# A change to a kernel

A Trainium2 kernel in Tile for eight cores. Each change is traced through the code before it is run; then its result is given, and at the end why.

## The inputs

From the reference program:

~~~python
D_MODEL = 2048
BATCH = 1
SEQ = 256
DEPTH = 1
ATTN_WIDTH = D_MODEL // 2
RWKV_WIDTH = D_MODEL - ATTN_WIDTH
ATTN_HEAD_DIM = 64
ATTN_HEADS = ATTN_WIDTH // (2 * ATTN_HEAD_DIM)
RWKV_HEAD_SIZE = 64
RWKV_HEADS = RWKV_WIDTH // RWKV_HEAD_SIZE
DECAY_LORA = 64
ICLR_LORA = 64
GATE_LORA = 160
D_FF = 5632
Q_BLOCK = 128
LN_EPS = 1e-5
ATTN_NORM_EPS = 1e-5
GN_EPS = 64e-5
ATTN_COLS = 3 * ATTN_WIDTH
RWKV_COLS = 3 * RWKV_WIDTH + DECAY_LORA + ICLR_LORA + GATE_LORA
IN_COLS = ATTN_COLS + RWKV_COLS
kernel_name = "hymba_diffattn_rwkv7_macaron_deepnorm"
~~~

The reference program's inputs, by name, type and shape, before any split over the cores:

~~~text
x: bfloat16 [1, 256, 2048]
ffn1_w_gate: bfloat16 [1, 2048, 5632]
ffn1_w_up: bfloat16 [1, 2048, 5632]
ffn1_w_down: bfloat16 [1, 5632, 2048]
ln1_g: bfloat16 [1, 2048]
ln1_b: bfloat16 [1, 2048]
w_in: bfloat16 [1, 2048, 6432]
lambda_q1: bfloat16 [1, 64]
lambda_k1: bfloat16 [1, 64]
lambda_q2: bfloat16 [1, 64]
lambda_k2: bfloat16 [1, 64]
attn_norm_g: bfloat16 [1, 128]
rwkv_mu: bfloat16 [1, 3360]
rwkv_w0: bfloat16 [1, 1024]
rwkv_w2: bfloat16 [1, 64, 1024]
rwkv_a0: bfloat16 [1, 1024]
rwkv_a2: bfloat16 [1, 64, 1024]
rwkv_g2: bfloat16 [1, 160, 1024]
rwkv_k_k: bfloat16 [1, 1024]
rwkv_k_a: bfloat16 [1, 1024]
rwkv_r_k: bfloat16 [1, 16, 64]
rwkv_gn_g: bfloat16 [1, 1024]
rwkv_gn_b: bfloat16 [1, 1024]
w_out: bfloat16 [1, 2048, 2048]
ln2_g: bfloat16 [1, 2048]
ln2_b: bfloat16 [1, 2048]
ffn2_w_gate: bfloat16 [1, 2048, 5632]
ffn2_w_up: bfloat16 [1, 2048, 5632]
ffn2_w_down: bfloat16 [1, 5632, 2048]
ln3_g: bfloat16 [1, 2048]
ln3_b: bfloat16 [1, 2048]
~~~

## The kernel

This version passes the check below. Parts that the changes do not touch are left out, as marked.

~~~python
import numpy as np
import ml_dtypes
import concourse.bass as bass
from concourse import mybir
DEBUG = None
GROUPS = [list(range(8))]
BF = mybir.dt.bfloat16
F32 = mybir.dt.float32
ACTF = mybir.ActivationFunctionType
ALU = mybir.AluOpType
AX = mybir.AxisListType
ALPHA = 2.0 ** 0.25
LN_EPS = 1e-5
GN_EPS = 64e-5
ATTN_EPS = 1e-5
LAMBDA_INIT = 0.2
ALL = ("core_a", "core_b", "hbm")
def input_shard_spec():
    spec = {}
    for n in ("ffn1", "ffn2"):
        spec[n + "_w_gate"] = (None, None, ALL)
        spec[n + "_w_up"] = (None, None, ALL)
        spec[n + "_w_down"] = (None, ALL, None)
    for n in ("w0", "a0", "k_k", "k_a", "gn_g", "gn_b", "r_k"):
        spec["rwkv_" + n] = (None, ALL) if n != "r_k" else (None, ALL, None)
    for n in ("w2", "a2", "g2"):
        spec["rwkv_" + n] = (None, None, ALL)
    return spec
# ... lines 29 to 40 left out
    names, off, cols = {}, 0, []
# ... lines 42 to 46 left out
def _bias_table():
    t = np.zeros((8, 128, 384), np.float64)
    q = np.arange(128)
    k = np.arange(256)
    for h in range(8):
        slope = 2.0 ** (-(h + 1))
        for half, (lo, n) in enumerate(((0, 128), (128, 256))):
            dist = (q[:, None] + 128 * half) - k[None, :n]
            t[h, :, lo:lo + n] = np.where(dist >= 0, -8.0 * slope * dist, -1e30)
    return t.astype(ml_dtypes.bfloat16)
def kernel(tc, ins, outs):
    nc = tc.nc
    V, S, P, T, SY = nc.vector, nc.scalar, nc.gpsimd, nc.tensor, nc.sync
    pid = nc.sync.partition_id()
    out = outs[0]
    def nosync(later, earlier):
        tc.add_manual_dep(later.ins, earlier.ins.name,
                          mybir.DependencyInfo(mybir.DependencyClass.NoSync, mybir.DependencyReason.DATA),
                          reason="order in bank")
# ... lines 66 to 71 left out
    with ExitStack() as es:
        cp = es.enter_context(tc.sbuf_pool(name="const", bufs=1))
# ... lines 74 to 76 left out
        def psum(shape, dt=F32, tag="sm"):
            return pp.tile(shape, dt, name="ps_" + tag, tag=tag, bufs=2 if tag == "sm" else 3)
        HT = ("ffa", "ffb")
        xtok = [ap.tile([128, 2048], BF, name="y", tag="y", bufs=2) for _ in range(2)]
        idt = cp.tile([128, 128], BF, name="idt")
        nc.scalar.dma_start(out=idt[:], in_=cdram[:, 0:128])
        cst = cp.tile([128, carr.shape[1]], BF, name="cst")
        C = {k: cst[:, o:o + n] for k, (o, n) in names.items()}
        C["ident"] = idt[:]
        inflight = []
        def ld(dst, src, depth=3):
            d = SY.dma_start(out=dst, in_=src)
            if len(inflight) >= depth:
                tc.add_manual_dep(d.ins, inflight[-depth].ins.name,
                                  mybir.DependencyInfo(mybir.DependencyClass.Sync, mybir.DependencyReason.DATA),
                                  reason="few loads in flight")
            inflight.append(d)
        lq = cp.tile([128, 4, 64], BF, name="lq")
        for j, nm in enumerate(("lambda_q1", "lambda_k1", "lambda_q2", "lambda_k2")):
            nc.gpsimd.dma_start(out=lq[:, j, :], in_=ins[nm][0].partition_broadcast(128))
        def load_x(q):
            for h in range(2):
                SY.dma_start(out=xtok[h][:, q * 512:(q + 1) * 512],
                             in_=ins["x"][0, 128 * h:128 * h + 128, q * 512:(q + 1) * 512])
        def load_gu(n, hook=None):
            gu = []
            for kk in range(8):
                if hook and kk % 2 == 0:
                    hook(kk // 2)
                t = wp.tile([128, 2, 1408], BF, name="wgu", tag="wgu", bufs=8)
# ... lines 107 to 117 left out
        def load_dn(n):
            ld_ = ld if n == "ffn2" else (lambda o, i_: SY.dma_start(out=o, in_=i_))
            wd = [wp.tile([128, 2048], BF, name="wdn", tag="wdn", bufs=6) for _ in range(6)]
            for f in range(2):
                fs = slice(1024 * f, 1024 * f + 1024)
                for j in range(6):
                    if j > 0:
                        ld_(wd[j][:, fs], ins[n + "_w_down"][0, j * 128 - 64:j * 128 + 64, fs])
                    else:
                        ld_(wd[j][64:128, fs], ins[n + "_w_down"][0, 0:64, fs])
            return wd
        gu1 = load_gu("ffn1", load_x)
        lngb = []
        for n in (1,):
            t = cp.tile([128, 2, 256], BF, name=f"ln{n}")
            for j, s in enumerate("gb"):
                nc.gpsimd.dma_start(
                    out=t[:, j, :],
                    in_=ins[f"ln{n}_{s}"][0].rearrange("(c f) -> c f", c=8).unsqueeze(1).to_broadcast([8, 16, 256]))
            lngb.append(t)
        xown = cp.tile([128, 2, 256], BF, name="xown")
        for h in range(2):
            SY.dma_start(out=xown[:, h, :],
                         in_=ins["x"][0, bass.ds(pid * 16 + 128 * h, 16), :].rearrange("t (c f) -> c t f", c=8))
        prow = cp.tile([16, 128], BF, name="prow")
        V.memset(prow[:], 0.0)
        cols = {}
        def prows(names_, src, eng=nc.gpsimd):
            j = len(cols)
            for n_, nm in enumerate(names_):
                cols[nm] = j + n_
            eng.dma_start(out=prow[j:j + len(names_), 0:src.shape[-1]], in_=src)
        mu = ins["rwkv_mu"]
        prows(["mu_r", "mu_k", "mu_v"],
              mu[0, 0:3072].rearrange("(a f) -> a f", a=3)[:, bass.ds(pid * 128, 128)], SY)
        prows(["mu_wa", "mu_g0"], mu[0, 3072:3328].rearrange("(a f) -> a f", a=2))
        prows(["mu_g1"], mu[:, 3328:3360])
        prows(["w0"], ins["rwkv_w0"][:, :])
        prows(["a0"], ins["rwkv_a0"][:, :])
        prows(["k_k"], ins["rwkv_k_k"][:, :])
        prows(["k_a"], ins["rwkv_k_a"][:, :])
        prows(["r_k"], ins["rwkv_r_k"][:].rearrange("o h k -> o (h k)"))
        wd1 = load_dn("ffn1")
        biast = cp.tile([128, 384], BF, name="biast")
# ... lines 162 to 165 left out
        def load_cols(lst):
            for nm, base in lst:
                t = wp.tile([128, 16, 128], BF, name="w_" + nm)
                for e in range(4):
                    ld(t[:, 4 * e:4 * e + 4, :],
                       win[512 * e:512 * e + 512, bass.ds(pid * 128 + base, 128)].rearrange("(k p) f -> p k f", p=128))
                wcol[nm] = t
        load_cols((("k", 4096), ("r", 3072), ("v", 5120)))
        wl = wp.tile([128, 16, 288], BF, name="wl")
        for e in range(4):
            ld(wl[:, 4 * e:4 * e + 4, :], win[512 * e:512 * e + 512, 6144:6432].rearrange("(k p) f -> p k f", p=128))
        lora2 = cp.tile([128, 128], BF, name="lora2")
        SY.dma_start(out=lora2[0:64, :], in_=ins["rwkv_w2"][0])
        SY.dma_start(out=lora2[64:128, :], in_=ins["rwkv_a2"][0])
        g2a = cp.tile([128, 128], BF, name="g2a")
        g2b = cp.tile([32, 128], BF, name="g2b")
        SY.dma_start(out=g2a[:], in_=ins["rwkv_g2"][0, 0:128, :])
        SY.dma_start(out=g2b[:], in_=ins["rwkv_g2"][0, 128:160, :])
        gnb = cp.tile([128, 2, 128], BF, name="gnb")
        SY.dma_start(out=gnb[:, 0, :], in_=ins["rwkv_gn_g"][0].partition_broadcast(128))
        SY.dma_start(out=gnb[:, 1, :], in_=ins["rwkv_gn_b"][0].partition_broadcast(128))
        ang = cp.tile([128, 128], BF, name="ang")
        SY.dma_start(out=ang[:], in_=ins["attn_norm_g"][0].partition_broadcast(128))
        for n in (2, 3):
            t = cp.tile([128, 2, 256], BF, name=f"ln{n}")
            for j, s in enumerate("gb"):
                SY.dma_start(
                    out=t[:, j, :],
                    in_=ins[f"ln{n}_{s}"][0].rearrange("(c f) -> c f", c=8).unsqueeze(1).to_broadcast([8, 16, 256]))
            lngb.append(t)
        load_cols((("aq", 0), ("ak", 1024), ("av", 2048)))
        wo = []
        for j in range(2):
            t = wp.tile([128, 2048], BF, name=f"wo{j}")
            for e in range(2):
                ld(t[:, 1024 * e:1024 * e + 1024], ins["w_out"][0, bass.ds(pid * 128 + 1024 * j, 128), 1024 * e:1024 * e + 1024])
            wo.append(t)
        avg = cp.tile([128, 128], F32, name="avg")
        nc.scalar.dma_start(out=avg[:], in_=adram[:])
        gu2 = load_gu("ffn2")
        wd2 = load_dn("ffn2")
        xT = [ap.tile([128, 16, 128], BF, name="xT", tag="xall", bufs=2) for _ in range(2)]
        xe = [None, None]
        for q in range(4):
            for h in range(2):
                ps = psum([128, 4, 128], BF, "sm")
                for k in range(4):
                    T.transpose(ps[:, k, :], xtok[h][:, (q * 4 + k) * 128:(q * 4 + k + 1) * 128], C["ident"])
                xe[h] = (V.tensor_copy if h else S.copy)(xT[h][:, q * 4:(q + 1) * 4, :], ps[:])
        with tc.issue_after(xe[0].ins), tc.issue_after(xe[1].ins):
            lt = cp.tile([128, 2, 64], F32, name="lt")
            V.tensor_tensor(lt[:, 0, :], lq[:, 0, :], lq[:, 1, :], ALU.mult)
            V.tensor_tensor(lt[:, 1, :], lq[:, 2, :], lq[:, 3, :], ALU.mult)
            ls = cp.tile([128, 2], F32, name="ls")
            V.tensor_reduce(ls[:], lt[:], axis=AX.X, op=ALU.add)
            le = cp.tile([128, 2], F32, name="le")
            S.activation(le[:], ls[:], ACTF.Exp)
            nlam = cp.tile([128, 1], F32, name="nlam")
# ... lines 224 to 227 left out
        def evac(o, i_):
            evac_flip[0] ^= 1
            if evac_flip[0]:
                V_last[0] = V.tensor_copy(o, i_)
            else:
                S_last[0] = S.copy(o, i_)
# ... lines 234 to 257 left out
        def evac2(e, o, i_):
            if e:
                V.tensor_copy(o, i_)
            else:
                S.copy(o, i_)
        def new_acc(h):
            return [psum([128, 4, 128], F32, HT[h]) for _ in range(3)]
        def swiglu_h(acc):
            sil = ap.tile([128, 6, 128], F32, name="sil", tag="sil", bufs=1)
            hT = ap.tile([128, 6, 128], BF, name="hT", tag="hT", bufs=2)
            S.activation(sil[64:128, 0:4, :], acc[0][0:64, :, :], ACTF.Silu)
            S.activation(sil[0:64, 1:5, :], acc[0][64:128, :, :], ACTF.Silu)
            S.activation(sil[64:128, 4:6, :], acc[1][0:64, 0:2, :], ACTF.Silu)
            S.activation(sil[0:64, 5, :], acc[1][64:128, 0, :], ACTF.Silu)
            V.tensor_tensor(hT[64:128, 0, :], sil[64:128, 0, :], acc[1][64:128, 1, :], ALU.mult)
            V.tensor_tensor(hT[:, 1:3, :], sil[:, 1:3, :], acc[1][:, 2:4, :], ALU.mult)
            V.tensor_tensor(hT[:, 3:6, :], sil[:, 3:6, :], acc[2][:, 0:3, :], ALU.mult)
            return hT
        def down(hT, wd, hooks={}):
            y = ap.tile([128, 2048], BF, name="y", tag="y", bufs=2)
            for fc in range(4):
                ps = psum([128, 512], F32, "sm")
                after = hooks[fc]() if fc in hooks else None
                for j in range(6):
                    sl = slice(0, 128) if j > 0 else slice(64, 128)
                    m = T.matmul(ps[:], hT[sl, j, :], wd[j][sl, fc * 512:(fc + 1) * 512], start=(j == 0), stop=(j == 5))
                    if j == 0 and after is not None:
                        nosync(m, after)
                evac(y[:, fc * 512:(fc + 1) * 512], ps[:])
            return y
        def a2a(y, h):
            r = ap.tile([128, 8, 256], BF, name="rcv", tag="rcv", bufs=2)
            with tc.collective(replica_groups=GROUPS, shared_outs=[r[:]], sems=1, stream=f"half{h}") as cc:
                inc = cc.remote_dma_broadcast_einops(r[:], y[:], remote_sem=cc.sems[0],
                                                     rearrange="R (S t) (c f) -> S (c t) R f", sizes=dict(c=8, t=16))
                cc.wait_inc(cc.sems[0], inc, acquire=[r[:]])
            return r
        def ag(src, h, last=False):
            r = ap.tile([128, 8, 256], BF, name="xall", tag="xall", bufs=2)
            with tc.collective(replica_groups=GROUPS, shared_outs=[r[:]], sems=1, stream=f"half{h}") as cc:
                if last:
                    inc = cc.remote_dma_broadcast_einops(r[:], src[:], remote_sem=cc.sems[0],
                                                         repeat="R (c t) f -> S (R t) c f", sizes=dict(c=8, t=16))
                else:
                    inc = cc.remote_dma_broadcast_einops(r[:], src[:], remote_sem=cc.sems[0], repeat="R p f -> S p R f")
                cc.wait_inc(cc.sems[0], inc, acquire=[r[:]])
            return r
        def ln(r, res, coef, gb, tg, last=False):
            hh_ = HT.index(tg)
            box = {}
            def stage1():
                ps = psum([128, 256], F32, tg)
                T.matmul(ps[:], resw[coef][:], res[:], start=True, stop=False)
                for s in range(8):
                    m = T.matmul(ps[:], C["ident"], r[:, s, :], start=False, stop=(s == 7))
                st = ap.tile([128, 8], F32, name="st", tag="st", bufs=2)
                s2 = ap.tile([128, 1], F32, name="st2", tag="st2", bufs=2)
                junk = ap.tile([128, 256], BF, name="junk", tag="junk", bufs=1)
                V.tensor_reduce(st[:, 0:1], ps[:], axis=AX.X, op=ALU.add)
                S.activation(junk[:], ps[:], ACTF.Square, accum_out=s2[:])
                box.update(ps=ps, st=st, s2=s2)
                return m
            def stage2():
                st, ps = box["st"], box["ps"]
                ps2 = psum([128, 4], F32, tg)
                T.matmul(ps2[:, 0:3], avg[:], epst[coef][:], start=True, stop=False)
                T.matmul(ps2[:, 0:1], avg[:], st[:, 0:1], start=False, stop=False)
                T.matmul(ps2[:, 2:3], navg[:], st[:, 0:1], start=False, stop=False)
                m = T.matmul(ps2[:, 1:2], avg[:], box["s2"][:], start=False, stop=True)
                V.tensor_copy(st[:, 2:5], ps2[:, 0:3])
                V.scalar_tensor_tensor(st[:, 5:6], st[:, 2:3], st[:, 4:5], st[:, 3:4], ALU.mult, ALU.add)
                P.tensor_tensor(st[:, 6:7], st[:, 5:6], mhalf[:, 0:1], ALU.pow)
                z = ap.tile([128, 256], F32, name="z", tag="z", bufs=2)
                V.scalar_tensor_tensor(z[:], ps[:], st[:, 2:3], gb[:, 0, :], ALU.subtract, ALU.mult)
                xb = ap.tile([128, 256], BF, name="xb", tag="xb", bufs=2)
                V.scalar_tensor_tensor(xb[:], z[:], st[:, 6:7], gb[:, 1, :], ALU.mult, ALU.add)
                box.update(z=z, xb=xb)
                return m
            def stage3():
                st, z, xb = box["st"], box["z"], box["xb"]
                if last:
                    return ag(xb, hh_, True), None
                pst = psum([128, 2, 128], BF, tg)
                for j in range(2):
                    T.transpose(pst[:, j, :], xb[:, j * 128:(j + 1) * 128], C["ident"])
                xt = ap.tile([128, 256], BF, name="xt", tag="xt", bufs=2)
                S_last[0] = S.copy(xt[:], pst[:].rearrange("p a b -> p (a b)"))
                xa = ag(xt, hh_)
                rs = ap.tile([128, 256], F32, name="resid", tag="resid", bufs=4)
                V_last[0] = V.scalar_tensor_tensor(rs[:], z[:], st[:, 6:7], gb[:, 1, :], ALU.mult, ALU.add)
                return xa, rs
            return stage1, stage2, stage3
        def ln_all(*a, **k):
            s1, s2, s3 = ln(*a, **k)
            s1()
            s2()
            return s3()
        def xall_ap(xa, k):
            c, j = divmod(k, 2)
            return xa[:, :, j * 128 + c * 16:j * 128 + c * 16 + 16]
        mhalf = cp.tile([128, 2], F32, name="mhalf")
        resw, epst = {}, {}
        ident32 = cp.tile([128, 128], F32, name="ident32")
        navg = cp.tile([128, 128], F32, name="navg")
        resid = []
        with tc.issue_after(xe[0].ins), tc.issue_after(xe[1].ins):
            V.memset(mhalf[:], -0.5)
            V.tensor_copy(ident32[:], C["ident"])
            for cf_ in (0.5, 1.0):
                w = cp.tile([128, 128], F32, name=f"resw{cf_}")
                V.tensor_scalar(w[:], ident32[:], ALPHA / cf_, None, ALU.mult)
                resw[cf_] = w
                e = cp.tile([128, 3], F32, name=f"epst{cf_}")
# ... lines 371 to 373 left out
        acc = {0: new_acc(0), 1: new_acc(1)}
        rhs1 = lambda k, h: xT[h][:, k, :]
        for k in range(12):
            for h in range(2):
                gateup(rhs1, gu1, h, acc, (k,))
        gateup(rhs1, gu1, 0, acc, range(12, 16), True)
        gateup(rhs1, gu1, 1, acc, range(12, 14))
        mid1 = lambda: gateup(rhs1, gu1, 1, acc, range(14, 16), True)
        rA = a2a(down(swiglu_h(acc[0]), wd1, {2: mid1}), 0)
        with tc.issue_after(V_last[0].ins), tc.issue_after(S_last[0].ins):
            V.tensor_scalar(navg[:], avg[:], -1.0, None, ALU.mult)
            for h in range(2):
                t = ap.tile([128, 256], F32, name="resid", tag="resid", bufs=4)
                S.copy(t[:], xown[:, h, :])
                resid.append(t)
        hB = swiglu_h(acc[1])
        l1, l2, l3 = ln(rA, resid[0], 0.5, lngb[0], HT[0])
        yB = down(hB, wd1, {2: l1, 3: l2})
        xa0, res0 = l3()
        rB = a2a(yB, 1)
        last_evac = [V_last[0], S_last[0]]
        hold = ExitStack()
# ... lines 396 to 399 left out
        prm = cp.tile([128, 16], F32, name="prm")
        V.tensor_copy(prm[:], pst_[:])
        pc = lambda nm, n=128: prm[0:n, cols[nm]:cols[nm] + 1]
        drv = cp.tile([128, 4], F32, name="drv")
        V.tensor_scalar(drv[:, 0:1], pc("w0"), 0.5, None, ALU.mult)
        V.tensor_scalar(drv[:, 1:2], pc("a0"), 0.5, None, ALU.mult)
        V.tensor_scalar(drv[:, 2:3], pc("k_a"), 0.5, None, ALU.mult)
        V.tensor_scalar(drv[:, 3:4], pc("k_a"), -0.5, 1.0, ALU.mult, ALU.add)
        w0h, a0h, kah, omka = (drv[:, j:j + 1] for j in range(4))
        ang8 = cp.tile([128, 128], F32, name="ang8")
        V.tensor_scalar(ang8[:], ang[:], 1.0 - LAMBDA_INIT, None, ALU.mult)
        hold.close()
        lraw = ap.tile([128, 3, 257], F32, name="lraw")
        raw = ap.tile([128, 3, 257], F32, name="raw")
        V.memset(lraw[:, :, 0:1], 0.0)
        V.memset(raw[:, :, 0:1], 0.0)
        qk = ap.tile([128, 2, 256], BF, name="qk")
        vat = ap.tile([128, 2, 128], BF, name="vat")
        KBZs = [ap.tile([128, 2, 2, 128], BF, name=f"KBZ{h}") for h in range(2)]
        for t in KBZs:
            P.memset(t[:], 0.0)
        Z0 = ap.tile([128, 128], BF, name="zst", tag="zst", bufs=3)
        V.memset(Z0[:], 0.0)
        state = [Z0]
        hook_dep = [None]
        def mm16(xa, o, w_of):
            for k in range(16):
                m = T.matmul(o.rearrange("p (r t) -> p r t", t=16), w_of(k), xall_ap(xa, k), start=(k == 0), stop=(k == 15))
                if k == 0 and hook_dep[0] is not None:
                    nosync(m, hook_dep[0])
                    hook_dep[0] = None
        def proj_rw(h, xa, hooks=()):
            tsl = slice(1 + 128 * h, 129 + 128 * h)
            b0 = psum([128, 3, 128], F32, HT[h])
            b1 = psum([128, 3, 128], F32, HT[h])
            hooks = list(hooks)
            for j, nm in enumerate("krv"):
                if hooks and j != 1:
                    hook_dep[0] = hooks.pop(0)()
                mm16(xa, b1[:, j, :], lambda k: wcol[nm][:, k, :])
            S.copy(raw[:, :, tsl], b1[:])
            for j, (lo, n) in enumerate(((0, 128), (128, 128), (256, 32))):
                mm16(xa, b0[0:n, j, :], lambda k: wl[:, k, lo:lo + n])
            V.tensor_copy(lraw[:, 0:2, tsl], b0[:, 0:2, :])
            V.tensor_copy(lraw[0:32, 2, tsl], b0[0:32, 2, :])
        def proj_at(h, xa):
            b2 = psum([128, 3, 128], F32)
            mm16(xa, b2[:, 0, :], lambda k: wcol["aq"][:, k, :])
            mm16(xa, b2[:, 1, :], lambda k: wcol["ak"][:, k, :])
            mm16(xa, b2[:, 2, :], lambda k: wcol["av"][:, k, :])
            S.copy(qk[:, :, 128 * h:128 * h + 128], b2[:, 0:2, :])
            vT = ap.tile([128, 128], BF, name="vT", tag="vT", bufs=1)
            V.tensor_copy(vT[:], b2[:, 2, :])
            pv = psum([128, 128], BF)
            T.transpose(pv[:], vT[:], C["ident"])
            S.copy(vat[:, h, :], pv[:])
        def attn(h):
            nk = 128 * (h + 1)
            boff = 0 if h == 0 else 128
            es_ = ap.tile([128, 2, 256], F32, name="es", tag="es", bufs=1)
            sm = ap.tile([128, 8], F32, name="asm", tag="asm", bufs=2)
            for m in range(2):
                ps = psum([128, 256], F32)
                sl = slice(64 * m, 64 * m + 64)
                T.matmul(ps[:, 0:nk], qk[sl, 0, 128 * h:128 * h + 128], qk[sl, 1, 0:nk], start=True, stop=False)
                T.matmul(ps[:, 0:nk], C["ident"], biast[:, boff:boff + nk], start=False, stop=True)
                V.tensor_reduce(sm[:, m:m + 1], ps[:, 0:nk], axis=AX.X, op=ALU.max)
                V.tensor_scalar(sm[:, 2 + m:3 + m], sm[:, m:m + 1], -0.125, None, ALU.mult)
                S.activation(es_[:, m, 0:nk], ps[:, 0:nk], ACTF.Exp, bias=sm[:, 2 + m:3 + m], scale=0.125,
                             accum_out=sm[:, 4 + m:5 + m])
            V.reciprocal(sm[:, 6:8], sm[:, 4:6])
            V.tensor_tensor(sm[:, 7:8], sm[:, 7:8], nlam[:], ALU.mult)
            pb = ap.tile([128, 256], BF, name="pb", tag="pb", bufs=1)
            V.tensor_scalar(es_[:, 1, 0:nk], es_[:, 1, 0:nk], sm[:, 7:8], None, ALU.mult)
            V.scalar_tensor_tensor(pb[:, 0:nk], es_[:, 0, 0:nk], sm[:, 6:7], es_[:, 1, 0:nk], ALU.mult, ALU.add)
            pst = psum([128, 2, 128], BF)
            pT = ap.tile([128, 2, 128], BF, name="pT", tag="pT", bufs=1)
            for j in range(h + 1):
                T.transpose(pst[:, j, :], pb[:, j * 128:(j + 1) * 128], C["ident"])
            S.copy(pT[:, 0:h + 1, :], pst[:, 0:h + 1, :])
            po = psum([128, 128], F32)
            for j in range(h + 1):
                T.matmul(po[:], pT[:, j, :], vat[:, j, :], start=(j == 0), stop=(j == h))
            sq = ap.tile([128, 128], F32, name="asq", tag="asq", bufs=1)
            sn = ap.tile([128, 4], F32, name="asn", tag="asn", bufs=2)
            V.tensor_scalar(sq[:], po[:], 2.0 ** 70, -(2.0 ** 70), ALU.min, ALU.max)
            S.activation(sq[:], sq[:], ACTF.Square, scale=2.0 ** -32, accum_out=sn[:, 0:1])
            V.tensor_scalar(sn[:, 1:2], sn[:, 0:1], 1.0 / 128, ATTN_EPS * 2.0 ** -64, ALU.mult, ALU.add)
            V.tensor_scalar(sn[:, 3:4], sn[:, 0:1], 2.0 ** 64, 2.0 ** -32, ALU.is_lt, ALU.mult)
            P.tensor_tensor(sn[:, 2:3], sn[:, 1:2], mhalf[:, 0:1], ALU.pow)
            V.tensor_tensor(sn[:, 2:3], sn[:, 2:3], sn[:, 3:4], ALU.mult)
            ob = ap.tile([128, 128], BF, name="aob", tag="aob", bufs=1)
            V.scalar_tensor_tensor(ob[:], po[:], sn[:, 2:3], ang8[:], ALU.mult, ALU.mult)
            pst2 = psum([128, 128], BF)
            T.transpose(pst2[:], ob[:], C["ident"])
            oT = ap.tile([128, 128], BF, name="oT", tag="oTa", bufs=2)
            S.copy(oT[:], pst2[:])
            return oT, ob
        psum_ = psum
        bc2 = lambda nm: C[nm].unsqueeze(1).to_broadcast([128, 2, C[nm].shape[1]])
        def rwkv(h):
            tmp = lambda shape, dt, nm, bufs=2: ap.tile(shape, dt, name=nm, tag="rw_" + nm, bufs=bufs)
            psum = lambda shape, dt: psum_(shape, dt, HT[h])
            KBZ = KBZs[h]
            cur = slice(1 + 128 * h, 129 + 128 * h)
            prv = slice(128 * h, 128 + 128 * h)
            ld = tmp([128, 3, 128], F32, "ld", 1)
            V.tensor_tensor(ld[:, 0:2, :], lraw[:, 0:2, prv], lraw[:, 0:2, cur], ALU.subtract)
            V.tensor_tensor(ld[0:32, 2, :], lraw[0:32, 2, prv], lraw[0:32, 2, cur], ALU.subtract)
            lsb = tmp([128, 128], BF, "lsb")
            lsg = tmp([128, 2, 128], F32, "lsg", 1)
            ls0 = tmp([128, 128], F32, "ls0", 1)
            V.scalar_tensor_tensor(ls0[:], ld[:, 0, :], pc("mu_wa"), lraw[:, 0, cur], ALU.mult, ALU.add)
            V.scalar_tensor_tensor(lsg[:, 0, :], ld[:, 1, :], pc("mu_g0"), lraw[:, 1, cur], ALU.mult, ALU.add)
            V.scalar_tensor_tensor(lsg[0:32, 1, :], ld[0:32, 2, :], pc("mu_g1", 32), lraw[0:32, 2, cur], ALU.mult, ALU.add)
            S.activation(lsb[0:64, :], ls0[0:64, :], ACTF.Tanh)
            V.tensor_copy(lsb[64:128, :], ls0[64:128, :])
            sg = tmp([128, 2, 128], BF, "sg")
            S.activation(lsg[:, 0, :], lsg[:, 0, :], ACTF.Tanh, scale=0.5)
            S.activation(lsg[0:32, 1, :], lsg[0:32, 1, :], ACTF.Tanh, scale=0.5)
            V.tensor_scalar(sg[:, 0, :], lsg[:, 0, :], 0.5, 0.5, ALU.mult, ALU.add)
            V.tensor_scalar(sg[0:32, 1, :], lsg[0:32, 1, :], 0.5, 0.5, ALU.mult, ALU.add)
            d = tmp([128, 3, 128], F32, "d", 1)
            V.tensor_tensor(d[:], raw[:, :, prv], raw[:, :, cur], ALU.subtract)
            krv = tmp([128, 3, 128], F32, "krv", 1)
            for j, nm in enumerate(("mu_k", "mu_r", "mu_v")):
                V.scalar_tensor_tensor(krv[:, j, :], d[:, j, :], pc(nm), raw[:, j, cur], ALU.mult, ALU.add)
            kf, rf, vf = (krv[:, j, :] for j in range(3))
            vb = tmp([128, 128], BF, "vb")
            S.copy(vb[:], vf)
            pw = psum([128, 128], F32)
            T.matmul(pw[:], lora2[0:64, :], lsb[0:64, :], start=True, stop=True)
            pa = psum([128, 128], F32)
            T.matmul(pa[:], lora2[64:128, :], lsb[64:128, :], start=True, stop=True)
            thw = tmp([128, 128], F32, "thw", 1)
            S.activation(thw[:], pw[:], ACTF.Tanh, bias=w0h, scale=0.5)
            tha = tmp([128, 128], F32, "tha")
            S.activation(tha[:], pa[:], ACTF.Tanh, bias=a0h, scale=0.5)
            lw = tmp([128, 128], F32, "lw", 1)
            cf = -0.5 * float(np.exp(-0.5))
            V.tensor_scalar(lw[:], thw[:], cf, cf, ALU.mult, ALU.add)
            cum = tmp([128, 128], F32, "cum", 1)
            V.tensor_tensor_scan(cum[:], C["reset"], lw[:], 0.0, ALU.mult, ALU.add)
            Pt = tmp([128, 2, 65], F32, "Pt")
            V.memset(Pt[:, :, 0:1], 1.0)
            S.activation(Pt[:, :, 1:65], cum[:].rearrange("p (c t) -> p c t", c=2), ACTF.Exp)
            iP = tmp([128, 128], F32, "iP")
            S.activation(iP[:], cum[:], ACTF.Exp, scale=-1.0)
            kk = tmp([128, 128], F32, "kk")
            V.tensor_scalar(kk[:], kf, pc("k_k"), None, ALU.mult)
            kk2 = tmp([128, 128], BF, "kk2", 1)
            S.activation(kk2[:], kk[:], ACTF.Square)
            pn = psum([128, 2], F32)
            T.matmul(pn[:], kk2[:], C["blkind"], start=True, stop=True)
            rt = tmp([128, 4], F32, "rt")
            V.tensor_scalar(rt[:, 0:2], pn[:], 1e-24, None, ALU.max)
# ... lines 556 to 558 left out
            rn = psum([128, 128], F32)
            T.matmul(rn[:], rtb[:].rearrange("p h k -> p (h k)"), ident32[:], start=True, stop=True)
            V.tensor_tensor(kk[:], kk[:], rn[:], ALU.mult)
            km = tmp([128, 128], F32, "km")
            V.tensor_scalar(km[:], tha[:], kah, omka, ALU.mult, ALU.add)
            V.tensor_tensor(km[:], km[:], kf, ALU.mult)
            bt = tmp([128, 128], F32, "bt")
            V.tensor_scalar(bt[:], tha[:], 0.5, 0.5, ALU.mult, ALU.add)
            V.tensor_tensor(bt[:], bt[:], kk[:], ALU.mult)
            AR = tmp([128, 2, 128], BF, "AR")
            c2 = lambda a: a.rearrange("p (c t) -> p c t", c=2)
            V.tensor_tensor(c2(AR[:, 0, :]), c2(kk[:]), Pt[:, :, 0:64], ALU.mult)
            V.tensor_tensor(c2(AR[:, 1, :]), c2(rf), Pt[:, :, 1:65], ALU.mult)
            Kt = tmp([128, 128], BF, "Kt")
            V.tensor_tensor(Kt[:], km[:], iP[:], ALU.mult)
            Bt = tmp([128, 128], BF, "Bt")
            V.tensor_tensor(Bt[:], bt[:], iP[:], ALU.mult)
            rk = tmp([128, 128], BF, "rk")
            V.scalar_tensor_tensor(rk[:], rf, pc("r_k"), km[:], ALU.mult, ALU.mult)
            KM = tmp([128, 2, 2, 128], BF, "KM")
            BX = tmp([128, 2, 3, 128], BF, "BX")
            BM = BX
            hs = lambda hh: slice(64 * hh, 64 * hh + 64)
            arv = lambda hh: AR[hs(hh), :, :].rearrange("p a t -> p (a t)")
            for hh in range(2):
                psb = psum([128, 384], F32)
                T.matmul(psb[:, 0:256], Bt[hs(hh), :], arv(hh), start=True, stop=True)
                T.matmul(psb[:, 256:384], AR[hs(hh), 0, :], Bt[hs(hh), :], start=True, stop=True)
                V.tensor_tensor(BX[:, hh, :, :].rearrange("p a t -> p (a t)"), psb[:], C["maskbx"], ALU.mult)
            for hh in range(2):
                psk = psum([128, 256], F32)
                T.matmul(psk[:], Kt[hs(hh), :], arv(hh), start=True, stop=True)
                V.tensor_tensor(KM[:, hh, :, :].rearrange("p a t -> p (a t)"), psk[:], C["maskk"], ALU.mult)
            V_ = tmp([128, 128], BF, "Vt")
            W = tmp([128, 2, 2, 64], BF, "W", 3)
            pst = psum([128, 4, 128], BF)
            for j, a in enumerate((Kt[:], Bt[:], vb[:], AR[:, 0, :])):
                T.transpose(pst[:, j, :], a, C["ident"])
            S.copy(V_[:], pst[:, 2, :])
            S.copy(W[:, :, 0, :], pst[:, 3, :].rearrange("p (h k) -> p h k", h=2))
            for c in range(2):
                rs_ = slice(64 * c, 64 * c + 64)
                S.copy(KBZ[rs_, c, :, :], pst[rs_, 0:2, :])
            pl = psum([128, 2, 64], F32)
            for hh in range(2):
                T.matmul(pl[:, hh, :], KM[:, hh, 0, :], V_[:, hs(hh)], start=True, stop=True)
            S.copy(W[:, :, 1, :], pl[:])
            X = [BX[:, hh, 2, :] for hh in range(2)]
            XT = [BM[:, hh, 0, :] for hh in range(2)]
            U0 = tmp([128, 128], BF, "U0")
            WA = tmp([128, 128], BF, "WA")
            for st_ in range(6):
                last = st_ == 5
                pq = None
                if not last:
                    pq = psum([128, 2, 2, 128], F32)
                    sq = tmp([128, 2, 2, 128], BF, "sq")
                    nX, nXT = [], []
                    for hh in range(2):
                        if st_ < 4:
                            T.matmul(pq[:, hh, 0, :], XT[hh], X[hh], start=True, stop=True)
                        T.matmul(pq[:, hh, 1, :], X[hh], XT[hh], start=True, stop=True)
                        o = slice(0 if st_ < 4 else 1, 2)
                        evac2(hh, sq[:, hh, o, :], pq[:, hh, o, :])
                        nX.append(sq[:, hh, 0, :])
                        nXT.append(sq[:, hh, 1, :])
                pw_ = psum([128, 2, 2, 64], F32)
                for hh in range(2):
# ... lines 627 to 630 left out
                if last:
                    S.copy(WA[:].rearrange("p (h k) -> p h k", h=2), pw_[:, :, 0, :])
                    V.tensor_scalar(U0[:].rearrange("p (h k) -> p h k", h=2), pw_[:, :, 1, :], -1.0, None, ALU.mult)
                else:
                    Wn = tmp([128, 2, 2, 64], BF, "W", 3)
                    evac2(st_ % 2, Wn[:], pw_[:])
                    W = Wn
                    X, XT = nX, nXT
            QT = tmp([128, 128], BF, "QT")
            psq = psum([128, 128], F32)
            for hh in range(2):
                T.matmul(psq[hs(hh), :], WA[:, hs(hh)], BM[:, hh, 1, :], start=True, stop=True)
            V.tensor_tensor(QT[:], AR[:, 1, :], psq[:], ALU.subtract)
            GT = tmp([128, 2, 128], BF, "GT")
            psg = psum([128, 2, 128], F32)
            for c in range(2):
                T.matmul(psg[:, c, :], WA[:], KBZ[:, c, 1, :], start=True, stop=True)
            V.tensor_tensor(GT[:], bc2("ident"), psg[:], ALU.subtract)
            zs = [state[0]]
            for c in range(2):
                psz = psum([128, 128], F32)
                T.matmul(psz[:], KBZ[:, c, 0, :], V_[:], start=True, stop=False)
                T.matmul(psz[:], KBZ[:, c, 1, :], U0[:], start=False, stop=False)
                T.matmul(psz[:], GT[:, c, :], zs[c][:], start=False, stop=True)
                zn = ap.tile([128, 128], BF, name="zst", tag="zst", bufs=3)
                V.scalar_tensor_tensor(zn[:], psz[:], Pt[:, c, 64:65], C["blkones"], ALU.mult, ALU.mult)
                zs.append(zn)
            state[0] = zs[2]
            yst = tmp([128, 2, 16], F32, "yst")
            yn = tmp([128, 128], F32, "yn", 1)
            py = psum([128, 128], F32)
            m0 = None
            for hh in range(2):
                m = T.matmul(py[:, hs(hh)], KM[:, hh, 1, :], V_[:, hs(hh)], start=(hh == 0), stop=False, skip_group_check=True)
                if hh:
                    nosync(m, m0)
                else:
                    m0 = m
                m = T.matmul(py[:, hs(hh)], BM[:, hh, 1, :], U0[:, hs(hh)], start=False, stop=False, skip_group_check=True)
                nosync(m, m0)
            for c in range(2):
                cs = slice(64 * c, 64 * c + 64)
                T.matmul(py[cs, :], QT[:, cs], zs[c][:], start=False, stop=True, skip_group_check=True)
            for hh in range(2):
                V.bn_stats(yst[:, hh, 0:6], py[:, hs(hh)])
                V.bn_aggr(yst[:, hh, 6:8], yst[:, hh, 0:6])
            V.tensor_scalar(yst[:, :, 8:9], yst[:, :, 7:8], GN_EPS, None, ALU.add)
            P.tensor_tensor(yst[:, :, 9:10], yst[:, :, 8:9], mhalf[:].unsqueeze(2), ALU.pow)
            for hh in range(2):
                V.tensor_scalar(yn[:, hs(hh)], py[:, hs(hh)], yst[:, hh, 6:7], yst[:, hh, 9:10], ALU.subtract, ALU.mult)
            V.tensor_tensor(yn[:], yn[:], gnb[:, 0, :], ALU.mult)
            V.tensor_tensor(yn[:], yn[:], gnb[:, 1, :], ALU.add)
            pbn = psum([128, 2], F32)
            T.matmul(pbn[:], rk[:], C["blkind"], start=True, stop=True)
            bon = tmp([128, 2], F32, "bon", 1)
            V.tensor_copy(bon[:], pbn[:])
            for hh in range(2):
                V.scalar_tensor_tensor(yn[:, hs(hh)], V_[:, hs(hh)], bon[:, hh:hh + 1], yn[:, hs(hh)], ALU.mult, ALU.add)
            pg = psum([128, 128], F32)
            T.matmul(pg[:], sg[:, 0, :], g2a[:], start=True, stop=False)
            T.matmul(pg[:], sg[0:32, 1, :], g2b[:], start=False, stop=True)
            ob = tmp([128, 128], BF, "ob", 1)
            V.tensor_tensor(ob[:], yn[:], pg[:], ALU.mult)
            pst2 = psum([128, 128], BF)
            T.transpose(pst2[:], ob[:], C["ident"])
            oT = ap.tile([128, 128], BF, name="oTr", tag="oTr", bufs=2)
            S.copy(oT[:], pst2[:])
            return oT, ob
        def wout(oa, orw):
            y = ap.tile([128, 2048], BF, name="y", tag="y", bufs=2)
            for fc in range(4):
                ps = psum([128, 512], F32, "sm")
                T.matmul(ps[:], oa[:], wo[0][:, fc * 512:(fc + 1) * 512], start=True, stop=False)
                T.matmul(ps[:], orw[:], wo[1][:, fc * 512:(fc + 1) * 512], start=False, stop=True)
                evac(y[:, fc * 512:(fc + 1) * 512], ps[:])
            return y
        dbg = DEBUG
        obs = [None, None]
        x2 = []
        def dump(h, oba, obr):
            if dbg in ("attn", "rwkv"):
                o = oba if dbg == "attn" else obr
                nc.sync.dma_start(out=out[0, 128 * h:128 * h + 128, 0:128], in_=o[:])
        m1, m2, m3 = ln(rB, resid[1], 0.5, lngb[0], HT[1])
        proj_rw(0, xa0)
        m1()
        m2()
        xa1, res1 = m3()
        xas = [xa0, xa1]
        oTr0, obr0 = rwkv(0)
        proj_at(0, xa0)
        oTa0, oba0 = attn(0)
        proj_rw(1, xa1)
        proj_at(1, xa1)
        x2.append(ln_all(a2a(wout(oTa0, oTr0), 0), res0, 1.0, lngb[1], HT[0]))
        oTr1, obr1 = rwkv(1)
        oTa1, oba1 = attn(1)
        x2.append(ln_all(a2a(wout(oTa1, oTr1), 1), res1, 1.0, lngb[1], HT[1]))
        dump(0, oba0, obr0)
        dump(1, oba1, obr1)
        rhs2 = lambda k, h: xall_ap(x2[h][0], k)
        fin = []
        acc2 = {h: new_acc(h) for h in range(2)}
        gateup(rhs2, gu2, 0, acc2, range(12))
        gateup(rhs2, gu2, 0, acc2, range(12, 16), True)
        gateup(rhs2, gu2, 1, acc2, range(14))
        mid2 = lambda: gateup(rhs2, gu2, 1, acc2, range(14, 16), True)
        rA = a2a(down(swiglu_h(acc2[0]), wd2, {2: mid2}), 0)
        fin.append(ln_all(rA, x2[0][1], 0.5, lngb[2], HT[0], last=True)[0])
        rB = a2a(down(swiglu_h(acc2[1]), wd2), 1)
        fin.append(ln_all(rB, x2[1][1], 0.5, lngb[2], HT[1], last=True)[0])
        if dbg in ("x1", "x2"):
            src = xas if dbg == "x1" else [x2[0][0], x2[1][0]]
            for h in range(2):
                nc.sync.dma_start(out=out[0, 128 * h:128 * h + 128, :], in_=src[h][:].rearrange("p r f -> p (r f)"))
        if dbg is None:
            for h in range(2):
                for e, eng in enumerate((nc.sync, nc.scalar)):
                    es_ = slice(64 * e, 64 * e + 64)
                    eng.dma_start(out=out[0, 128 * h + 64 * e:128 * h + 64 * e + 64, :],
                                  in_=fin[h][es_, :, :].rearrange("p c f -> p (c f)"))
~~~

## The check

Each version is built for the chip and then run in the instruction-level simulator with its race detector on. The run must end, and the outputs must be finite and agree with the reference within bounds. A version can fail by a data race, a semaphore race, a deadlock, NaN or inf, wrong values, a read of memory that it has not written, or a refusal by the build. The simulator fills memory that was never written with NaN and refuses most reads of bytes that still belong to an earlier tile. Tile gives a tile its slot at its first write; tiles of one tag take their slots in the order in which the code first writes them, while other ready work may be reordered; a deadlock over slots is found when the kernel is built.

## Change 1, to the kernel above

~~~diff
--- before.py
+++ after.py
@@ -170,10 +170,10 @@
                     ld(t[:, 4 * e:4 * e + 4, :],
                        win[512 * e:512 * e + 512, bass.ds(pid * 128 + base, 128)].rearrange("(k p) f -> p k f", p=128))
                 wcol[nm] = t
-        load_cols((("k", 4096), ("r", 3072), ("v", 5120)))
         wl = wp.tile([128, 16, 288], BF, name="wl")
         for e in range(4):
             ld(wl[:, 4 * e:4 * e + 4, :], win[512 * e:512 * e + 512, 6144:6432].rearrange("(k p) f -> p k f", p=128))
+        load_cols((("k", 4096), ("r", 3072), ("v", 5120)))
         lora2 = cp.tile([128, 128], BF, name="lora2")
         SY.dma_start(out=lora2[0:64, :], in_=ins["rwkv_w2"][0])
         SY.dma_start(out=lora2[64:128, :], in_=ins["rwkv_a2"][0])
@@ -401,6 +401,9 @@
         V.tensor_copy(prm[:], pst_[:])
         pc = lambda nm, n=128: prm[0:n, cols[nm]:cols[nm] + 1]
         drv = cp.tile([128, 4], F32, name="drv")
+        omu = cp.tile([128, 16], F32, name="omu")
+        V.tensor_scalar(omu[:], prm[:], -1.0, 1.0, ALU.mult, ALU.add)
+        om = lambda nm, n=128: omu[0:n, cols[nm]:cols[nm] + 1]
         V.tensor_scalar(drv[:, 0:1], pc("w0"), 0.5, None, ALU.mult)
         V.tensor_scalar(drv[:, 1:2], pc("a0"), 0.5, None, ALU.mult)
         V.tensor_scalar(drv[:, 2:3], pc("k_a"), 0.5, None, ALU.mult)
@@ -408,6 +411,10 @@
         w0h, a0h, kah, omka = (drv[:, j:j + 1] for j in range(4))
         ang8 = cp.tile([128, 128], F32, name="ang8")
         V.tensor_scalar(ang8[:], ang[:], 1.0 - LAMBDA_INIT, None, ALU.mult)
+        half = cp.tile([128, 1], F32, name="half")
+        V.memset(half[:], 0.5)
+        warm = cp.tile([128, 1], F32, name="warm")
+        S.activation(warm[:], drv[:, 0:1], ACTF.Exp, scale=0.0)
         hold.close()
         lraw = ap.tile([128, 3, 257], F32, name="lraw")
         raw = ap.tile([128, 3, 257], F32, name="raw")
@@ -433,17 +440,25 @@
             b0 = psum([128, 3, 128], F32, HT[h])
             b1 = psum([128, 3, 128], F32, HT[h])
             hooks = list(hooks)
+            def hook():
+                if hooks:
+                    hook_dep[0] = hooks.pop(0)()
+            for j, (lo, n) in enumerate(((0, 128), (128, 128), (256, 32))):
+                mm16(xa, b0[0:n, j, :], lambda k: wl[:, k, lo:lo + n])
+            lt1 = ap.tile([128, 3, 128], F32, name="lt1", tag="lt1", bufs=1)
+            V.tensor_copy(lraw[:, :, tsl], b0[:])
+            for j, (nm, n) in enumerate((("mu_wa", 128), ("mu_g0", 128), ("mu_g1", 32))):
+                S.activation(lt1[0:n, j, :], b0[0:n, j, :], ACTF.Identity, scale=om(nm, n))
+            kt1 = ap.tile([128, 3, 128], F32, name="kt1", tag="kt1", bufs=1)
             for j, nm in enumerate("krv"):
-                if hooks and j != 1:
-                    hook_dep[0] = hooks.pop(0)()
+                hook()
                 mm16(xa, b1[:, j, :], lambda k: wcol[nm][:, k, :])
             S.copy(raw[:, :, tsl], b1[:])
-            for j, (lo, n) in enumerate(((0, 128), (128, 128), (256, 32))):
-                mm16(xa, b0[0:n, j, :], lambda k: wl[:, k, lo:lo + n])
-            V.tensor_copy(lraw[:, 0:2, tsl], b0[:, 0:2, :])
-            V.tensor_copy(lraw[0:32, 2, tsl], b0[0:32, 2, :])
+            for j, nm in enumerate(("mu_k", "mu_r", "mu_v")):
+                S.activation(kt1[:, j, :], b1[:, j, :], ACTF.Identity, scale=om(nm))
+            return lt1, kt1
         def proj_at(h, xa):
-            b2 = psum([128, 3, 128], F32)
+            b2 = psum([128, 3, 128], F32, "sm" if h == 0 else HT[1])
             mm16(xa, b2[:, 0, :], lambda k: wcol["aq"][:, k, :])
             mm16(xa, b2[:, 1, :], lambda k: wcol["ak"][:, k, :])
             mm16(xa, b2[:, 2, :], lambda k: wcol["av"][:, k, :])
@@ -497,43 +512,32 @@
             return oT, ob
         psum_ = psum
         bc2 = lambda nm: C[nm].unsqueeze(1).to_broadcast([128, 2, C[nm].shape[1]])
-        def rwkv(h):
+        def rwkv(h, lt1, kt1):
             tmp = lambda shape, dt, nm, bufs=2: ap.tile(shape, dt, name=nm, tag="rw_" + nm, bufs=bufs)
             psum = lambda shape, dt: psum_(shape, dt, HT[h])
             KBZ = KBZs[h]
             cur = slice(1 + 128 * h, 129 + 128 * h)
             prv = slice(128 * h, 128 + 128 * h)
-            ld = tmp([128, 3, 128], F32, "ld", 1)
-            V.tensor_tensor(ld[:, 0:2, :], lraw[:, 0:2, prv], lraw[:, 0:2, cur], ALU.subtract)
-            V.tensor_tensor(ld[0:32, 2, :], lraw[0:32, 2, prv], lraw[0:32, 2, cur], ALU.subtract)
             lsb = tmp([128, 128], BF, "lsb")
             lsg = tmp([128, 2, 128], F32, "lsg", 1)
             ls0 = tmp([128, 128], F32, "ls0", 1)
-            V.scalar_tensor_tensor(ls0[:], ld[:, 0, :], pc("mu_wa"), lraw[:, 0, cur], ALU.mult, ALU.add)
-            V.scalar_tensor_tensor(lsg[:, 0, :], ld[:, 1, :], pc("mu_g0"), lraw[:, 1, cur], ALU.mult, ALU.add)
-            V.scalar_tensor_tensor(lsg[0:32, 1, :], ld[0:32, 2, :], pc("mu_g1", 32), lraw[0:32, 2, cur], ALU.mult, ALU.add)
+            V.scalar_tensor_tensor(ls0[:], lraw[:, 0, prv], pc("mu_wa"), lt1[:, 0, :], ALU.mult, ALU.add)
             S.activation(lsb[0:64, :], ls0[0:64, :], ACTF.Tanh)
-            V.tensor_copy(lsb[64:128, :], ls0[64:128, :])
-            sg = tmp([128, 2, 128], BF, "sg")
-            S.activation(lsg[:, 0, :], lsg[:, 0, :], ACTF.Tanh, scale=0.5)
-            S.activation(lsg[0:32, 1, :], lsg[0:32, 1, :], ACTF.Tanh, scale=0.5)
-            V.tensor_scalar(sg[:, 0, :], lsg[:, 0, :], 0.5, 0.5, ALU.mult, ALU.add)
-            V.tensor_scalar(sg[0:32, 1, :], lsg[0:32, 1, :], 0.5, 0.5, ALU.mult, ALU.add)
-            d = tmp([128, 3, 128], F32, "d", 1)
-            V.tensor_tensor(d[:], raw[:, :, prv], raw[:, :, cur], ALU.subtract)
+            S.copy(lsb[64:128, :], ls0[64:128, :])
             krv = tmp([128, 3, 128], F32, "krv", 1)
             for j, nm in enumerate(("mu_k", "mu_r", "mu_v")):
-                V.scalar_tensor_tensor(krv[:, j, :], d[:, j, :], pc(nm), raw[:, j, cur], ALU.mult, ALU.add)
+                V.scalar_tensor_tensor(krv[:, j, :], raw[:, j, prv], pc(nm), kt1[:, j, :], ALU.mult, ALU.add)
             kf, rf, vf = (krv[:, j, :] for j in range(3))
             vb = tmp([128, 128], BF, "vb")
-            S.copy(vb[:], vf)
             pw = psum([128, 128], F32)
             T.matmul(pw[:], lora2[0:64, :], lsb[0:64, :], start=True, stop=True)
             pa = psum([128, 128], F32)
             T.matmul(pa[:], lora2[64:128, :], lsb[64:128, :], start=True, stop=True)
             thw = tmp([128, 128], F32, "thw", 1)
             S.activation(thw[:], pw[:], ACTF.Tanh, bias=w0h, scale=0.5)
-            tha = tmp([128, 128], F32, "tha")
+            kk2 = tmp([128, 128], BF, "kk2", 1)
+            S.activation(kk2[:], kf, ACTF.Square, scale=pc("k_k"))
+            tha = tmp([128, 128], F32, "tha", 1)
             S.activation(tha[:], pa[:], ACTF.Tanh, bias=a0h, scale=0.5)
             lw = tmp([128, 128], F32, "lw", 1)
             cf = -0.5 * float(np.exp(-0.5))
@@ -543,12 +547,10 @@
             Pt = tmp([128, 2, 65], F32, "Pt")
             V.memset(Pt[:, :, 0:1], 1.0)
             S.activation(Pt[:, :, 1:65], cum[:].rearrange("p (c t) -> p c t", c=2), ACTF.Exp)
-            iP = tmp([128, 128], F32, "iP")
+            iP = tmp([128, 128], F32, "iP", 1)
             S.activation(iP[:], cum[:], ACTF.Exp, scale=-1.0)
-            kk = tmp([128, 128], F32, "kk")
+            kk = tmp([128, 128], F32, "kk", 1)
             V.tensor_scalar(kk[:], kf, pc("k_k"), None, ALU.mult)
-            kk2 = tmp([128, 128], BF, "kk2", 1)
-            S.activation(kk2[:], kk[:], ACTF.Square)
             pn = psum([128, 2], F32)
             T.matmul(pn[:], kk2[:], C["blkind"], start=True, stop=True)
             rt = tmp([128, 4], F32, "rt")
@@ -559,12 +561,13 @@
             rn = psum([128, 128], F32)
             T.matmul(rn[:], rtb[:].rearrange("p h k -> p (h k)"), ident32[:], start=True, stop=True)
             V.tensor_tensor(kk[:], kk[:], rn[:], ALU.mult)
-            km = tmp([128, 128], F32, "km")
-            V.tensor_scalar(km[:], tha[:], kah, omka, ALU.mult, ALU.add)
+            km = tmp([128, 128], F32, "km", 1)
+            S.activation(km[:], tha[:], ACTF.Identity, scale=kah, bias=omka)
             V.tensor_tensor(km[:], km[:], kf, ALU.mult)
-            bt = tmp([128, 128], F32, "bt")
-            V.tensor_scalar(bt[:], tha[:], 0.5, 0.5, ALU.mult, ALU.add)
+            bt = tmp([128, 128], F32, "bt", 1)
+            S.activation(bt[:], tha[:], ACTF.Identity, scale=0.5, bias=half[:])
             V.tensor_tensor(bt[:], bt[:], kk[:], ALU.mult)
+            S.copy(vb[:], vf)
             AR = tmp([128, 2, 128], BF, "AR")
             c2 = lambda a: a.rearrange("p (c t) -> p c t", c=2)
             V.tensor_tensor(c2(AR[:, 0, :]), c2(kk[:]), Pt[:, :, 0:64], ALU.mult)
@@ -596,9 +599,6 @@
                 T.transpose(pst[:, j, :], a, C["ident"])
             S.copy(V_[:], pst[:, 2, :])
             S.copy(W[:, :, 0, :], pst[:, 3, :].rearrange("p (h k) -> p h k", h=2))
-            for c in range(2):
-                rs_ = slice(64 * c, 64 * c + 64)
-                S.copy(KBZ[rs_, c, :, :], pst[rs_, 0:2, :])
             pl = psum([128, 2, 64], F32)
             for hh in range(2):
                 T.matmul(pl[:, hh, :], KM[:, hh, 0, :], V_[:, hs(hh)], start=True, stop=True)
@@ -609,6 +609,23 @@
             WA = tmp([128, 128], BF, "WA")
             for st_ in range(6):
                 last = st_ == 5
+                if st_ == 2:
+                    for c in range(2):
+                        rs_ = slice(64 * c, 64 * c + 64)
+                        S.copy(KBZ[rs_, c, :, :], pst[rs_, 0:2, :])
+                if st_ == 1:
+                    sg = tmp([128, 2, 128], BF, "sg")
+                    for j, (nm, n) in enumerate((("mu_g0", 128), ("mu_g1", 32))):
+                        V.scalar_tensor_tensor(lsg[0:n, j, :], lraw[0:n, j + 1, prv], pc(nm, n), lt1[0:n, j + 1, :], ALU.mult, ALU.add)
+                        S.activation(lsg[0:n, j, :], lsg[0:n, j, :], ACTF.Tanh, scale=0.5)
+                        S.activation(sg[0:n, j, :], lsg[0:n, j, :], ACTF.Identity, scale=0.5, bias=half[0:n, :])
+                    pbn = psum([128, 2], F32)
+                    T.matmul(pbn[:], rk[:], C["blkind"], start=True, stop=True)
+                    bon = tmp([128, 2], F32, "bon", 1)
+                    V.tensor_copy(bon[:], pbn[:])
+                    gbon = tmp([128, 128], F32, "gbon", 1)
+                    for hh in range(2):
+                        V.scalar_tensor_tensor(gbon[:, hs(hh)], V_[:, hs(hh)], bon[:, hh:hh + 1], gnb[:, 1, hs(hh)], ALU.mult, ALU.add)
                 pq = None
                 if not last:
                     pq = psum([128, 2, 2, 128], F32)
@@ -677,15 +694,9 @@
             V.tensor_scalar(yst[:, :, 8:9], yst[:, :, 7:8], GN_EPS, None, ALU.add)
             P.tensor_tensor(yst[:, :, 9:10], yst[:, :, 8:9], mhalf[:].unsqueeze(2), ALU.pow)
             for hh in range(2):
-                V.tensor_scalar(yn[:, hs(hh)], py[:, hs(hh)], yst[:, hh, 6:7], yst[:, hh, 9:10], ALU.subtract, ALU.mult)
-            V.tensor_tensor(yn[:], yn[:], gnb[:, 0, :], ALU.mult)
-            V.tensor_tensor(yn[:], yn[:], gnb[:, 1, :], ALU.add)
-            pbn = psum([128, 2], F32)
-            T.matmul(pbn[:], rk[:], C["blkind"], start=True, stop=True)
-            bon = tmp([128, 2], F32, "bon", 1)
-            V.tensor_copy(bon[:], pbn[:])
+                V.scalar_tensor_tensor(yn[:, hs(hh)], py[:, hs(hh)], yst[:, hh, 6:7], gnb[:, 0, hs(hh)], ALU.subtract, ALU.mult)
             for hh in range(2):
-                V.scalar_tensor_tensor(yn[:, hs(hh)], V_[:, hs(hh)], bon[:, hh:hh + 1], yn[:, hs(hh)], ALU.mult, ALU.add)
+                V.scalar_tensor_tensor(yn[:, hs(hh)], yn[:, hs(hh)], yst[:, hh, 9:10], gbon[:, hs(hh)], ALU.mult, ALU.add)
             pg = psum([128, 128], F32)
             T.matmul(pg[:], sg[:, 0, :], g2a[:], start=True, stop=False)
             T.matmul(pg[:], sg[0:32, 1, :], g2b[:], start=False, stop=True)
@@ -712,18 +723,17 @@
                 o = oba if dbg == "attn" else obr
                 nc.sync.dma_start(out=out[0, 128 * h:128 * h + 128, 0:128], in_=o[:])
         m1, m2, m3 = ln(rB, resid[1], 0.5, lngb[0], HT[1])
-        proj_rw(0, xa0)
-        m1()
+        lk0 = proj_rw(0, xa0, (m1,))
         m2()
         xa1, res1 = m3()
         xas = [xa0, xa1]
-        oTr0, obr0 = rwkv(0)
+        oTr0, obr0 = rwkv(0, *lk0)
         proj_at(0, xa0)
         oTa0, oba0 = attn(0)
-        proj_rw(1, xa1)
+        x2.append(ln_all(a2a(wout(oTa0, oTr0), 0), res0, 1.0, lngb[1], HT[0]))
+        lk1 = proj_rw(1, xa1)
         proj_at(1, xa1)
-        x2.append(ln_all(a2a(wout(oTa0, oTr0), 0), res0, 1.0, lngb[1], HT[0]))
-        oTr1, obr1 = rwkv(1)
+        oTr1, obr1 = rwkv(1, *lk1)
         oTa1, oba1 = attn(1)
         x2.append(ln_all(a2a(wout(oTa1, oTr1), 1), res1, 1.0, lngb[1], HT[1]))
         dump(0, oba0, obr0)
~~~

### Trace

1. The diff in order.
 - `wl` loads move ahead of `load_cols` for k, r, v (pool `wp`, queue SY, the `inflight` chain).
 - New const tiles `omu` [128,16], `half`, `warm`.
 - `proj_rw`: lora products into `b0` come first, then one copy `V.tensor_copy(lraw[:, :, tsl], b0[:])`, new `lt1` and `kt1` (bufs 1), and hooks before each of k, r, v.
 - `proj_at`: `b2` takes tag "ffb" for h=1.
 - `rwkv`: `ld` and `d` go; the shift uses `lt1`/`kt1`; `kk2` comes from a scaled Square; `tha, iP, kk, km, bt` drop to bufs 1; `km` and `bt` are made on ScalarE; `vb` copy moves later.
 - KBZ copies move to `st_ == 2`; `sg`, `pbn`, `bon`, `gbon` move to `st_ == 1`.
 - Group norm is folded into two `scalar_tensor_tensor` per head.
 - The driver passes `(m1,)` as hook and puts `x2.append(...)` for half 0 before `proj_rw(1)`.

2. Load order. Does `wl` need anything from `load_cols`? It only reads `win`. The depth-3 chain always points to an earlier load, `inflight[-depth]`, so no cycle arises from the swap. Each tile of `wp` here has its own name, so no slot is shared. Nothing wrong there.

3. New constants. `omu` reads all of `prm[:]`, which `V.tensor_copy(prm[:], pst_[:])` writes whole; how `pst_` is filled is left out, but that copy already read it all. `half` is memset to 0.5 before use. `warm` reads `drv[:, 0:1]`, written by the `pc("w0")` line above it. With `scale=0.0` its value is exp(0), and nobody reads it. `om("mu_g1", 32)` is `omu[0:32, c:c+1]`, fp32, a [P,1] pointer scale, and the Trainium skill (ScalarE activation LUTs) says scale and bias may be per-partition pointers. Legal.

4. `proj_rw(0, xa0, (m1,))`, first part. `b0 = psum([128, 3, 128], F32, HT[h])` is 1536 bytes of one bank of tag "ffa". The lora loop runs three trips:
 - j=0: lo=0, n=128, `b0[0:128, 0, :]`, columns 0 to 127, all partitions.
 - j=1: lo=128, n=128, `b0[0:128, 1, :]`, columns 128 to 255.
 - j=2: lo=256, n=32, weights `wl[:, k, 256:288]`, 32 columns, output `b0[0:32, 2, :]`, columns 256 to 383 on partitions 0 to 31.
 After the loop, is any byte of `b0[32:128, 2, :]` written? No other line names `b0` as an output, and there is no memset of it.

5. The next reader is `V.tensor_copy(lraw[:, :, tsl], b0[:])`. It covers three blocks on 128 partitions, so block 2 reads partitions 32 to 127, columns 256 to 383: 96 x 128 fp32 elements that this tile never received. The removed lines read `b0[:, 0:2, :]` and `b0[0:32, 2, :]` separately, which matches the written area exactly.
 Could a matmul with M=32 touch the other partitions? Per the Trainium skill's PSUM page, inactive partitions of a written quadrant keep their data, and here 32 outputs fill quadrant 0 exactly, so quadrants 1 to 3 are untouched.
 Does the slot hold anything? Tag "ffa" has 3 slots, and `new_acc(0)` first filled them with [128,4,128] accumulators, then the LayerNorm tiles of half 0 used them. So those 96 partitions hold an earlier tile's data, or NaN where nothing wrote. The check refuses most reads of bytes that still belong to an earlier tile. No later consumer matters: `lt1[0:n, j, :]`, `pc("mu_g1", 32)` and `lsg[0:n, ...]` stay within 32 partitions, so values would be unaffected, but the read itself is the fault. It is met on every schedule and every core.

6. Does building stop first? Slots in `rwkv`: `pst` is now live until `st_ == 2`, holding one of three "ffa" slots. Then `pl` takes one, freed by `S.copy(W[:, :, 1, :], pl[:])`; st 0 takes `pq` and `pw_`, needing two; at st 1 `pbn` is freed by `V.tensor_copy(bon[:], pbn[:])` and `pq`, `pw_` again use the two others. Each is released by a copy that depends only on tiles already written, and the KBZ copy reads `pst` alone. At st 2 the KBZ copies precede the `pq` allocation. In the last step only `pw_` is needed. No cycle. Lines 627 to 630 are left out, but they write `pw_`.

7. Hook and "ffb". `m1` takes stage 1's `ps`; `m2` takes `ps2`; `m3` takes `pst`: three slots, as the tag has. hB's accumulators are released by `swiglu_h(acc[1])` earlier. `hook()` runs three times but the list has one entry, so `hook_dep[0]` is set once, and the first k matmul clears it. The nosync edge goes from that matmul to an earlier one on the same engine. `proj_at(1)` needs "ffb" after `b0`, `b1`, whose readers are copies and activations in `proj_rw(1)`: free in time.

8. Reuse of single buffers. `lt1` and `kt1` of half 1 are first written in `proj_rw(1)`, behind the readers in `rwkv(0)` (`st_ == 1` is the last for `lt1`). Their release rests on instructions of `proj_rw(0)` and `rwkv(0)` only, none of which wait on `proj_rw(1)`. `tha`, `iP`, `kk`, `km`, `bt` live inside one call. `lraw[:, 0, prv]` for h=0 starts at column 0, memset to 0; for h=1 column 128 came from h=0.

9. Arithmetic. x_prev·mu + x·(1-mu) equals the old blend. `kk2` is (k_k·kf)², as before. `bt` is 0.5·tha+0.5. Group norm: (py-mean)·g·rstd + V·bon + b equals the old sum in another order. `gbon` reads V_ after `S.copy(V_[:], ...)` and `rk` is written before the loop. KBZ is first used in `psg`, after st 2. `sg` is written for [0:32] in block 1 and read as `sg[0:32, 1, :]`. These values stand.

10. Weighing. The build should go through, and values would agree if the chip's bytes were merely stale. The certain fault is the whole-tile copy of `b0` in `proj_rw(0)`, reading 96 partitions of block 2 that no matmul wrote in that tile. It should be the first failure, before any output exists, and it repeats at h=1. Forecast: an unwritten or stale PSUM read.

Verdict before the run: it reads memory that it has not written, or goes out of bounds (chance of passing: 4 in 100).

### Result

The version read memory that it had not written, or went out of bounds.

~~~text
concourse.bass_interp.WorkerFailure: Worker process crashed during simulation: 1 (exit code 1), 2 (exit code 1), 3 (exit code 1), 4 (exit code 1), 5 (exit code 1), 6 (exit code 1), 7 (exit code 1), 8 (exit code 1)
Worker 1 raised RuntimeError: Attempt to read data for psum tensor ps_ffa_908 (id: 27) accessed memory that's potentially conflicting with
- ps_ffa_382 (line 78, id: 10)
(The other workers' errors are in this exception's `raised`, and on stderr.)
~~~

## Trying a fix

Step 5 found this fault. The refused read is of `ps_ffa_908`, a tile of tag "ffa" such as `b0` of `proj_rw(0, xa0, (m1,))`; the bytes under block 2, partitions 32 to 127, still belong to the earlier `ps_ffa_382`, because only `b0[0:32, 2, :]` was written.

~~~diff
--- before.py
+++ after.py
@@ -447,5 +447,6 @@
                 mm16(xa, b0[0:n, j, :], lambda k: wl[:, k, lo:lo + n])
             lt1 = ap.tile([128, 3, 128], F32, name="lt1", tag="lt1", bufs=1)
-            V.tensor_copy(lraw[:, :, tsl], b0[:])
+            V.tensor_copy(lraw[:, 0:2, tsl], b0[:, 0:2, :])
+            V.tensor_copy(lraw[0:32, 2, tsl], b0[0:32, 2, :])
             for j, (nm, n) in enumerate((("mu_wa", 128), ("mu_g0", 128), ("mu_g1", 32))):
                 S.activation(lt1[0:n, j, :], b0[0:n, j, :], ACTF.Identity, scale=om(nm, n))
~~~

The two copies read only what the three product groups wrote, and every later reader of `lraw` block 2 stays within 32 partitions, so this refusal should go, for both halves. The other readers of `b0` already use `0:n`. What remains is a fault that the early stop hid, for example in the new order of half 0's `ln_all`. The build already went through, which speaks against a slot deadlock. Chance of passing: 85 in 100.

The patched version passed the check.

The pass confirms that the whole-tile read of `b0` was the fault. The message names only a tile of "ffa", so no run shows the same read of half 1 refused; both calls of `proj_rw` run the patched copies. The patched version was not run on a chip. The patch cures: block 2's stray read is gone, not hidden. It gives up only the merging of the two copies into one and adds no order. The printed code shows no other place to mend.

## Why change 1 failed

The deciding rule, that most reads of bytes which still belong to an earlier tile are refused, comes from the check's statement. Before the change the two copies stopped where the matmuls did, at partition 32 in block 2. On a chip (not run) stale values would land in `lraw[32:128, 2, :]`, but every printed reader of that block stops at partition 32, so they would reach no result.

The trace in hindsight. The forecast was right. Step 5 decided it, resting on the three trips worked out in step 4. The patched version keeps the moved KBZ copies, `pbn`, the single-buffered tiles and the folded norm, so its pass bears out the conclusions of steps 6 to 9 for the check only. Step 3 did not see how `pst_` is filled, and step 6 took the left-out lines to write `pw_`.

To carry over. When per-block copies out of a PSUM tile are merged into one, compare the merged extent with what each matmul wrote, partitions as well as columns, especially for a last block narrower than 128.
